# A change to a kernel

A Trainium2 kernel in raw Bass. Each change is traced through the code before it is run; then its result is given, and at the end why.

## The inputs

From the reference program:

~~~python
D_MODEL = 1024
BATCH = 1
SEQ = 1024
DEPTH = 1
DEC_BATCH = 8
DEC_SEQ = 8
PAST_LEN = 2048
PAGE_SIZE = 128
HEAD_DIM = 64
MLA_HEADS = 8
MLA_Q_RANK = 256
MLA_KV_RANK = 128
MLA_NOPE = 64
MLA_ROPE = 32
MLA_V = 64
DIL_HEADS = 8
DIL_PAIRS = ((128, 1), (512, 4), (2048, 16))
MAX_WINDOW = 2048
D_MIX = MLA_HEADS * MLA_V + DIL_HEADS * HEAD_DIM
IN_COLS = MLA_Q_RANK + MLA_KV_RANK + MLA_ROPE + 3 * DIL_HEADS * HEAD_DIM
D_FF = 2816
CONV_W = 3
ROPE_THETA = 10000.0
EPS = 1e-6
Q_BLOCK = 128
NEG = -1e30
MLA_SCALE = (MLA_NOPE + MLA_ROPE) ** -0.5
DIL_SCALE = HEAD_DIM ** -0.5
kernel_name = "hymba_mla_dilated_swa_convffn_step"
_drawn_inputs = setup_inputs
def setup_inputs(seed: int = 0) -> dict:
    key = jax.random.key(seed)
    ks = jax.random.split(key, 32)
    f32 = jnp.float32
    def nrm(k, shape, scale):
        return jax.random.normal(k, shape, f32) * scale
    def gain(k, shape):
        return 1.0 + 0.05 * jax.random.normal(k, shape, f32)
    n_pages = PAST_LEN // PAGE_SIZE
    n_pool = (DEC_BATCH * n_pages * 5) // 4
    w_buf = min(MAX_WINDOW, PAST_LEN)
    page_table = jax.random.permutation(ks[0], n_pool)[:DEC_BATCH * n_pages].reshape(DEC_BATCH, n_pages).astype(jnp.int32)
    return {
        "x_prompt": nrm(ks[1], (BATCH, SEQ, D_MODEL), 1.0),
        "x_sample": nrm(ks[2], (DEC_BATCH, DEC_SEQ, D_MODEL), 1.0),
        "cache_kv_latent": nrm(ks[3], (DEPTH, n_pool, PAGE_SIZE, MLA_KV_RANK), 1.0),
        "cache_k_rope": nrm(ks[4], (DEPTH, n_pool, PAGE_SIZE, MLA_ROPE), 1.0),
        "state_win_k": nrm(ks[5], (DEPTH, DEC_BATCH, w_buf, DIL_HEADS, HEAD_DIM), 1.0),
        "state_win_v": nrm(ks[6], (DEPTH, DEC_BATCH, w_buf, DIL_HEADS, HEAD_DIM), 1.0),
        "state_ffn_conv": nrm(ks[7], (DEPTH, DEC_BATCH, CONV_W - 1, D_FF), 1.0),
        "page_table": page_table,
        "g_attn": gain(ks[8], (DEPTH, D_MODEL)),
        "w_in": nrm(ks[9], (DEPTH, D_MODEL, IN_COLS), D_MODEL ** -0.5),
        "g_q_a": gain(ks[10], (DEPTH, MLA_Q_RANK)),
        "w_q_b": nrm(ks[11], (DEPTH, MLA_Q_RANK, MLA_HEADS * (MLA_NOPE + MLA_ROPE)), MLA_Q_RANK ** -0.5),
        "g_kv_a": gain(ks[12], (DEPTH, MLA_KV_RANK)),
        "w_uk": nrm(ks[13], (DEPTH, MLA_KV_RANK, MLA_HEADS * MLA_NOPE), MLA_KV_RANK ** -0.5),
        "w_uv": nrm(ks[14], (DEPTH, MLA_KV_RANK, MLA_HEADS * MLA_V), MLA_KV_RANK ** -0.5),
        "w_out": nrm(ks[15], (DEPTH, D_MIX, D_MODEL), D_MIX ** -0.5),
        "g_ffn": gain(ks[16], (DEPTH, D_MODEL)),
        "w_gate": nrm(ks[17], (DEPTH, D_MODEL, D_FF), D_MODEL ** -0.5),
        "w_up": nrm(ks[18], (DEPTH, D_MODEL, D_FF), D_MODEL ** -0.5),
        "conv_w": nrm(ks[19], (DEPTH, CONV_W, D_FF), CONV_W ** -0.5),
        "conv_b": nrm(ks[20], (DEPTH, D_FF), 0.01),
        "w_down": nrm(ks[21], (DEPTH, D_FF, D_MODEL), D_FF ** -0.5),
        "g_final": gain(ks[22], (D_MODEL,)),
    }
def setup_inputs(seed=0):
    import zlib
    import numpy as np
    out = dict(_drawn_inputs(seed))
    spreads = {}
    factors = {'cache_k_rope': 3.695, 'g_q_a': 8.0, 'conv_b': 8.0}
    for name, (base, spread) in spreads.items():
        noise = np.random.default_rng([zlib.crc32(name.encode()), seed]).standard_normal(out[name].shape)
        drawn = base * np.exp(spread * noise) if base else spread * noise
        out[name] = __import__('jax').numpy.asarray(drawn.astype(out[name].dtype))
    for name, factor in factors.items():
        out[name] = (out[name] * factor).astype(out[name].dtype)
    return out
~~~

## The kernel

This version passes the check below. Parts that the changes do not touch are left out, as marked.

~~~python
import concourse.bass as bass
from concourse import mybir
from contextlib import ExitStack
import numpy as np
F32 = mybir.dt.float32
F32R = mybir.dt.float32r
I32 = mybir.dt.int32
ALU = mybir.AluOpType
ACT = mybir.ActivationFunctionType
AX = mybir.AxisListType
P = 128
D_MODEL = 1024
SEQ = 1024
DEC_B = 8
DEC_T = 8
PAST = 2048
# ... lines 17 to 28 left out
HUGE = 3e38
# ... lines 30 to 34 left out
NT = PT + 1
NS = DEC_B * DEC_T
TOK = SEQ + NS
KC = D_MODEL // P
# ... lines 39 to 93 left out
class Step:
    last = False
    def __init__(self, n, half, odd):
        self.n, self.half, self.odd = n, half, odd
        self.first = isinstance(n, int) and n == 0
        self.second = isinstance(n, int) and n == 1
# ... lines 100 to 102 left out
    def of(n):
        step = Step(n, n // 2, n % 2)
        if n:
            step.back = Step.of(n - 1)
        return step
def staged(eng, prep, main, count=NT, lead=None):
    turns = (count - 2) // 2
    if lead is None:
        prep(Step.of(0))
        prep(Step.of(1))
    else:
        lead()
    main(Step.of(0))
    with eng.Fori(0, turns) as it:
        for u in range(2):
            here = Step(it * 2 + (1 + u), it + u, (1 + u) % 2)
            ahead = Step(it * 2 + (2 + u), it + 1, u)
            ahead.back = here
            prep(ahead)
            main(here)
    for n in range(2 * turns + 1, count):
        here, ahead = Step.of(n), Step.of(n + 1)
        here.last = n == count - 1
        if not here.last:
            ahead.last = n + 1 == count - 1
            prep(ahead)
        main(here)
def project(nc, sem, io):
    ctx = ExitStack()
    with ctx:
# ... lines 133 to 162 left out
        xms, xrs, cms, crs, half, eps = (st[:, a:b] for a, b in ((0, 1), (1, 2), (2, 4), (4, 6), (6, 8), (8, 10)))
# ... lines 164 to 166 left out
        S = {n: sem(n) for n in (
            "p_const wload0 wload1 wload2 wload3 xload0 xload1 rload0 rload1 w_hi w_lo p_half x_ms x_eps x_rs xn_ok xT_ps xT_hi xT_lo "
            "z0_ps z1_ps z2_ps z3_ps c_ms c_eps c_rs cn_ok cT_ps cT_hi cT_lo kr_a kr_ok d_a dq_ok dk_ok dv_ok "
            "q_ps q_nope q_a q_ok kv_ps k_nope k_rope v_ok "
            "o_c o_kr o_dq o_dk o_dv o_q o_k o_v sink").split()}
# ... lines 172 to 195 left out
        def _(sp):
            def load_x(t, src, rows=P):
                sp.dma_start(x[t.odd][0:rows, :], src).then_inc(S[f"xload{t.odd}"], 16)
            def load_rot(t, src, rows=P):
                sp.dma_start(rot[t.odd][0:rows, :], src).then_inc(S[f"rload{t.odd}"], 16)
            def load_w(n):
                if n >= SLOTS:
                    sp.wait_ge(S["w_lo"], n - SLOTS + 1)
# ... lines 204 to 263 left out
        def _(pool):
            nc.gpsimd.memset(half, -0.5).then_inc(S["p_half"], 1)
            nc.gpsimd.memset(eps, EPS).then_inc(S["p_half"], 1)
            pool.wait_ge(S["p_half"], 2)
            def rows_root(t):
                pool.wait_ge(S["x_ms"], t.n + 1)
                nc.gpsimd.tensor_tensor(xms, xms, eps[:, 0:1], ALU.add).then_inc(S["x_eps"], 1)
                pool.wait_ge(S["x_eps"], t.n + 1)
                nc.gpsimd.tensor_tensor(xrs, xms, half[:, 0:1], ALU.pow).then_inc(S["x_rs"], 1)
            def main(t):
                pool.wait_ge(S["c_ms"], t.n + 1)
                nc.gpsimd.tensor_tensor(cms, cms, eps, ALU.add).then_inc(S["c_eps"], 1)
# ... lines 276 to 279 left out
            def lead():
                rows_root(Step.of(0))
                rows_root(Step.of(1))
            staged(pool, lambda t: None, main, lead=lead)
        @block.scalar
        def _(act):
            def weights(a, b):
                for n in range(a, b):
                    act.wait_ge(S[f"wload{n % SLOTS}"], 16 * (n // SLOTS + 1))
                    nc.scalar.copy(flat(loads[n][1], n), slot(n)).then_inc(S["w_hi"], 1)
            def square(t):
                act.wait_ge(S[f"xload{t.odd}"], t.half * 16 + 16)
# ... lines 292 to 296 left out
            def prep(t):
                for i in range(2):
# ... lines 299 to 301 left out
                    nc.scalar.copy(xT_h[t.odd][:, 4 * i:4 * i + 4, :], xp[i][:]).then_inc(S["xT_hi"], 1)
            def main(t):
# ... lines 304 to 340 left out
            def lead():
                square(Step.of(0))
                weights(0, 4)
                prep(Step.of(0))
                weights(4, 8)
                square(Step.of(1))
                prep(Step.of(1))
                weights(8, len(loads))
            staged(act, prep, main, lead=lead)
        @block.vector
        def _(dve):
            def weights(a, b):
                for n in range(a, b):
                    dve.wait_ge(S["w_hi"], n + 1)
                    nc.vector.tensor_tensor(flat(loads[n][2], n), slot(n), flat(loads[n][1], n).bitcast(F32),
                                            ALU.subtract).then_inc(S["w_lo"], 1)
# ... lines 357 to 362 left out
            def prep(t):
# ... lines 364 to 379 left out
            def main(t):
# ... lines 381 to 391 left out
                dve.wait_ge(S[f"rload{t.odd}"], t.half * 16 + 16)
# ... lines 393 to 413 left out
            def lead():
                normalize(Step.of(0))
                weights(0, 4)
                prep(Step.of(0))
                weights(4, 8)
                normalize(Step.of(1))
                prep(Step.of(1))
                weights(8, len(loads))
            staged(dve, prep, main, lead=lead)
        @block.tensor
        def _(pe):
            def prep(t):
                if t.first:
                    pe.wait_ge(S["p_const"], 64)
                pe.wait_ge(S["xn_ok"], t.n + 1)
                for i in range(2):
                    if not t.first:
# ... lines 431 to 443 left out
            def group(t, g):
                c0, n = GROUPS[g]
                if t.first:
                    pe.wait_ge(S["w_lo"], need[g])
# ... lines 448 to 450 left out
                product(zp[g][:, 0:n], [(xT_h[t.odd][:, k, :], xT_l[t.odd][:, k, :], win_h[:, k, c0:c0 + n],
                                         win_l[:, k, c0:c0 + n]) for k in range(KC)], f"z{g}_ps")
            def main(t):
# ... lines 454 to 457 left out
                if not t.first:
# ... lines 459 to 464 left out
                if t.first:
                    pe.wait_ge(S["w_lo"], need["q"])
# ... lines 467 to 471 left out
                if t.first:
                    pe.wait_ge(S["w_lo"], need["kv"])
# ... lines 474 to 476 left out
            staged(pe, prep, main)
class Ring:
    def __init__(self, nc, sem, ps, tag, count):
        self.banks = [ps(f"{tag}_bank{i}", [P, 512]) for i in range(count)]
        self.S = {n: sem(f"{tag}_{n}") for n in ("bank_ps", "bank_hi", "bank_d", "bank_a")}
        self.use, self.by, self.free, self.high = {}, [], {}, {}
    def plan(self, turns, sides):
        used = {eng: [(e, sides[i].bank_use(e)) for i, e in turns[eng] if sides[i].bank_use(e)]
                for eng in ("tensor", "scalar", "vector")}
        self.by = [e for e, _ in used["tensor"]]
        self.use = {e: u for u, e in enumerate(self.by)}
        self.high = {e: n + 1 for n, e in enumerate(e for e, kind in used["scalar"] if kind == "hd")}
        self.free = {e: ("bank_a", n + 1) for n, e in enumerate(e for e, kind in used["scalar"] if kind == "a")}
        self.free |= {e: ("bank_d", n + 1) for n, e in enumerate(e for e, kind in used["vector"] if kind != "a")}
# ... lines 491 to 506 left out
class PromptSide:
    def __init__(self, nc, sem, sb, ps, io, kind, ring):
        self.nc, self.io, self.kind, self.ring = nc, io, kind, ring
# ... lines 510 to 530 left out
        self.S = {n: sem(t(n)) for n in (
            "table q_in0 q_in1 k_in0 k_in1 v_in k_lo k_ok v_hi v_lo neg_go exp recip norm o_ps o_a o_d o_out0 o_out1 sink").split()}
# ... lines 533 to 539 left out
    def plan(self):
        E = self.events = []
        def prep(n, what, f):
            for h in self.heads():
                E.append((("prep", n, what, h, f), 0.45))
# ... lines 545 to 550 left out
        prep(0, 0, 0)
        prep(0, 1, 0)
# ... lines 553 to 558 left out
        for k in range(self.STEPS):
# ... lines 560 to 566 left out
            if s == 0:
                if n:
                    pass
                else:
                    prep(0, 0, 1)
                prep(n, 1, 1)
# ... lines 573 to 576 left out
            if s == 5 and more:
                prep(n + 1, 0, 0)
                E.append((("split_v", n + 1), 0))
            if s == 6 and more:
                prep(n + 1, 1, 0)
# ... lines 582 to 592 left out
            if s == 7 and more:
                prep(n + 1, 0, 1)
# ... lines 595 to 598 left out
        for e, _ in E:
            if e[0] == "prep" and e[2] == 1:
# ... lines 601 to 603 left out
    def bank_use(self, e):
        return {"prep": "hd", "score": "d", "turn": "hd"}.get(e[0])
    def sync(self, sp, e):
        S, io, nc = self.S, self.io, self.nc
        what = e[0]
        if what in ("load_qk", "load_v"):
            n = e[1]
            rows = lambda ap: ap.rearrange("(j p) c -> p j c", p=P)
            c = slice(n * 2 * self.d, (n + 1) * 2 * self.d)
            cv = slice(n * 2 * HD, (n + 1) * 2 * HD)
            q, k, v = self.src
            if what == "load_qk":
                if n:
                    self.ring.ready(sp, ("prep", n - 1, 1, self.heads()[-1], 1))
                for f in range(2):
                    j = slice(4 * f, 4 * f + 4)
# ... lines 620 to 628 left out
        elif what == "store":
# ... lines 630 to 632 left out
            sp.dma_start(io["s_o"][self.row0 + n, :, f * 512:(f + 1) * 512], self.ot[:, f * 512:(f + 1) * 512])\
# ... lines 634 to 638 left out
        S, nc = self.S, self.nc
# ... lines 640 to 657 left out
    def scalar(self, act, e):
        S, R, nc = self.S, self.ring.S, self.nc
        if e[0] == "prep":
            _, n, what, h, f = e
            cols = slice(f * 512, f * 512 + 512)
# ... lines 663 to 666 left out
            if self.kind == 0:
                nc.scalar.copy(hi[0:QK, h, cols], bank[0:QK]).then_inc(R["bank_hi"], 1)
            else:
                for j in range(2):
                    src = bank[j * HD:(j + 1) * HD]
                    if what == 1:
                        nc.scalar.copy(self.kl[HD:P, j, cols], src).then_inc(S["sink"], 1)
                    nc.scalar.copy(hi[0:HD, j, cols], src).then_inc((S["sink"], R["bank_hi"])[j], 1)
        elif e[0] == "swap":
            _, n, f = e
            cols = slice(f * 512, f * 512 + 512)
            self.ring.done(act, ("prep", n, 1, 0, f))
            nc.scalar.copy(self.kl[0:HD, :, cols], self.kh[HD:P, :, cols]).then_inc(S["k_ok"], 1)
# ... lines 680 to 702 left out
    def vector(self, dve, e):
        S, R, nc = self.S, self.ring.S, self.nc
        if e[0] == "prep":
            _, n, what, h, f = e
            cols = slice(f * 512, f * 512 + 512)
            hi, lo, bank = (self.qh, self.kh)[what], (self.ql, self.kl)[what], self.ring.hi(dve, e)
            if self.kind == 0:
                nc.vector.tensor_tensor(lo[0:QK, h, cols], bank[0:QK], hi[0:QK, h, cols].bitcast(F32),
                                        ALU.subtract).then_inc(R["bank_d"], 1)
                return
            for j in range(2):
                nc.vector.tensor_tensor(hi[HD:P, j, cols], bank[j * HD:(j + 1) * HD],
                                        hi[0:HD, j, cols].bitcast(F32), ALU.subtract)\
# ... lines 716 to 755 left out
    def tensor(self, pe, e):
        S, R, nc = self.S, self.ring.S, self.nc
        if e[0] == "prep":
# ... lines 759 to 768 left out
        elif e[0] == "score":
            _, k, h, c = e
            n, s = divmod(k, PT)
            rows = slice(s * P, (s + 1) * P)
            c0, w = self.chunks(s)[c]
            cols = slice(c0, c0 + w)
            out = self.ring.take(pe, e)[:, 0:w]
            if s % 4 == 0 and h == 0 and c == 0:
                for what in range(2):
                    self.ring.done(pe, ("prep", n, what, self.heads()[-1], s // 4))
                if self.kind == 1:
                    pe.wait_ge(S["k_ok"], self.k_units["prep", n, 1, 0, s // 4])
            if self.kind == 0:
                r, terms = slice(0, QK), ((self.qh, self.kh), (self.qh, self.kl), (self.ql, self.kh))
            else:
                r, terms = slice(0, P), ((self.qh, self.kh), (self.qh, self.kl))
            for i, (x, y) in enumerate(terms):
                last = nc.tensor.matmul(out, x[r, h, rows], y[r, h, cols], start=(i == 0), stop=(i == len(terms) - 1))
# ... lines 787 to 797 left out
        elif e[0] == "value":
# ... lines 799 to 806 left out
            for u in range(self.units[s]):
                self.ring.done(pe, ("turn", k, u))
                for kb in range(2 * u, min(2 * u + 2, s + 1)):
                    for i, (x, y) in enumerate(((vh, self.ph), (vh, self.pl), (vl, self.ph))):
# ... lines 811 to 813 left out
class LatentSide:
    def __init__(self, nc, sem, sb, ps, io, prompt):
        self.nc, self.io = nc, io
# ... lines 817 to 847 left out
        self.S = {n: sem("m_" + n) for n in (
            "pages const q_in w_in new_in c_new0 c_new1 c_new2 qn_ok q3_h q3_l w_h w_l rw3_h rw3_l pre_h "
            "r3_h r3_l c_hi cs neg_go turn_go exp recip stored").split()}
# ... lines 851 to 857 left out
    def plan(self):
        B = DEC_B
        E = self.events = []
        early = self.early = [("setup",), ("load", 0, 0), ("load", 0, 1), ("load", 0, 2), ("load", 0, 3), ("pre_uk",), ("pre_qn",), ("pre_qr",), ("pre_new",),
                              ("pre_lat", 0), ("pre_lat", 1), ("rows", 0)]
        early += [("load", 1, i) for i in range(4)]
        for g in range(4 * B + 6):
            b, h = divmod(g, 4)
            if h == 3 and b + 2 < B:
                E.append((("load", b + 2, 0), 0))
            if h < 3 and 1 <= b and b + 1 < B:
                E.append((("load", b + 1, h + 1), 0))
# ... lines 870 to 899 left out
    def half(self, b):
        return slice(b % 2 * NS, b % 2 * NS + NS)
    def sync(self, sp, e):
        S, io = self.S, self.io
        if e[0] == "setup":
# ... lines 905 to 910 left out
            for i in range(2):
                sp.dma_start(self.fresh[i * NS:(i + 1) * NS, :], io["fresh"]).then_inc(S["const"], 16)
                sp.dma_start(self.fold[i * NS:(i + 1) * NS, :], io["ident"][0:NS, 0:NS]).then_inc(S["const"], 16)
            sp.wait_ge(S["pages"], 16)
        elif e[0] == "load":
# ... lines 916 to 936 left out
        elif e[0] == "final":
            self.ring.done(sp, e)
            sp.dma_start(io["s_o"].rearrange("k p t -> p k t")[:, 0:PAIRS, SEQ:TOK], self.oT[:]).then_inc(S["stored"], 16)
# ... lines 940 to 942 left out
        S, nc = self.S, self.nc
# ... lines 944 to 977 left out
        S, R, nc = self.S, self.ring.S, self.nc
# ... lines 979 to 1045 left out
    def vector(self, dve, e):
        S, R, nc = self.S, self.ring.S, self.nc
# ... lines 1048 to 1073 left out
        elif k in ("s", "s_new"):
# ... lines 1075 to 1077 left out
            if k == "s":
                src, tab, cols = bank[rows, :], self.zero[rows, 0:512], slice(512 * h, 512 * h + 512)
            else:
                src, tab, cols = bank[rows, 0:DEC_T], self.fresh[rows, :], slice(PAST, PAST + DEC_T)
            if e == ("s_new", 0):
                dve.wait_ge(S["const"], 64)
# ... lines 1084 to 1087 left out
            low, at = HUGE, 0
            if k == "s":
                self.ring.done(dve, ("s", e[1] - 1) if h else ("s_new", b))
                low, at = self.st[rows, h:h + 1], h + 1
            dve.sem_inc(S["neg_go"])
            nc.vector.tensor_tensor_reduce(out=self.pr[rows, cols], in0=src, in1=tab, scale=-MLA_SCALE, scalar=low,
                                           op0=ALU.add, op1=ALU.min, accum_out=self.st[rows, at:at + 1]).then_inc(R["bank_d"], 1)
# ... lines 1095 to 1108 left out
        elif k == "fold":
            b = e[1]
            t = slice(b * DEC_T, (b + 1) * DEC_T)
# ... lines 1112 to 1114 left out
    def tensor(self, pe, e):
        S, R, nc = self.S, self.ring.S, self.nc
        k = e[0]
        def product(out, terms):
            for i, (a, b) in enumerate(terms):
# ... lines 1120 to 1145 left out
        elif k == "pre_lat":
# ... lines 1147 to 1149 left out
            row = slice(j * HD, (j + 1) * HD)
# ... lines 1151 to 1169 left out
        elif k in ("s", "s_new"):
            b = e[1] // 4 if k == "s" else e[1]
            pair = slice(b - b % 2, b - b % 2 + 2)
# ... lines 1173 to 1180 left out
            else:
# ... lines 1182 to 1186 left out
                t = slice(b * DEC_T, (b + 1) * DEC_T)
                x, xl, y, out = self.cwT_h[:, t], self.cwT_l[:, t], self.rwT[:, t], bank[:, 0:DEC_T]
                product(out, ((qh, x), (qh, xl), (ql, x), (qr, y))).then_inc(R["bank_ps"], 1)
        elif k in ("p", "p_new"):
# ... lines 1191 to 1195 left out
            if k == "p":
                for j in range(8):
                    at = (8 * e[2] + j) * P
                    last = nc.tensor.transpose(bank[:, j * NS:(j + 1) * NS], self.pr[rows, at:at + P], one)
# ... lines 1200 to 1210 left out
        elif k == "fold":
            b = e[1]
            self.ring.done(pe, ("o", b))
            if b == 0:
                pe.wait_ge(S["const"], 64)
            product(bank[:, 0:NS], [(self.oe[:, i * P:(i + 1) * P], self.fold[:]) for i in range(2)])\
                .then_inc(R["bank_ps"], 1)
        elif k == "final":
            self.ring.done(pe, ("fold", DEC_B - 1))
            pe.wait_ge(S["w_l"], 1)
            for h in range(HEADS):
                cols = slice(h // 2 * P, h // 2 * P + P)
                last = product(bank[:, h * NS:(h + 1) * NS], ((self.wuv_h[:, cols], self.ol_h[:, h]),
                                                                (self.wuv_h[:, cols], self.ol_l[:, h]),
                                                                (self.wuv_l[:, cols], self.ol_h[:, h])))
            last.then_inc(R["bank_ps"], 1)
def weave(sides, spans):
    timed = []
    for i, (side, (a, b)) in enumerate(zip(sides, spans)):
        for n, e in enumerate(side.early if i else ()):
# ... lines 1231 to 1236 left out
def turns_of(order, later):
    return {eng: [x for _, x in sorted(((n + later.get(eng, {}).get((x[0], x[1][0]), 0), x) for n, x in enumerate(order)),
                                       key=lambda at: at[0])]
            for eng in ("sync", "gpsimd", "scalar", "vector", "tensor")}
LATENT_LATER = {
    "gpsimd": {(0, "over"): 8, (0, "split_v"): 11},
    "scalar": {(0, "exp"): 1, (0, "out"): 4, (0, "prep"): -1, (0, "turn"): -2, (1, "cT"): 2, (1, "exp"): 5,
        (1, "final"): 8, (1, "p"): -1, (1, "pre_qr"): 8, (1, "pre_uk"): -3, (1, "setup"): 5},
    "vector": {(0, "out"): -1, (0, "prep"): 1, (0, "score"): -1, (1, "cT"): 4, (1, "fold"): 3, (1, "p"): 1,
        (1, "s"): 2, (1, "s_new"): 1, (1, "setup"): 9},
    "tensor": {(0, "prep"): -1, (0, "turn"): -2, (1, "cT"): 2, (1, "final"): 5, (1, "fold"): 1, (1, "o"): -1,
        (1, "p"): 3},
}
DILATED_LATER = {
    "gpsimd": {(1, "v_split"): -15},
    "scalar": {(0, "exp"): 3, (0, "out"): 4, (0, "prep"): -3, (0, "swap"): 5, (1, "exp"): 3, (1, "fold"): 2,
        (1, "k_turn"): -1, (1, "q_block"): -4},
    "vector": {(0, "over"): -3, (0, "score"): -1, (1, "pre"): 3, (1, "score"): 1, (1, "value"): 2},
    "tensor": {(0, "prep"): -5, (0, "turn"): -2, (0, "value"): 2, (1, "k_turn"): -1, (1, "score"): 1},
# ... lines 1256 to 1289 left out
class WindowSide:
    def __init__(self, nc, sem, sb, ps, io, prompt):
        self.nc, self.io = nc, io
# ... lines 1293 to 1311 left out
        self.S = {n: sem("w_" + n) for n in (
            "const q_in k_in0 k_in1 k_in2 k_new0 k_new1 k_new2 v_in0 v_in1 v_new0 v_new1 pads neg_go turn_go "
            "qb s_ps s_free exp recip v_hi v_ok o_ps o_ok stored").split()}
        self.plan()
    KEYS = ((96, 96, 96, 96), (96 + DEC_T, 96, 96, 96), (P, P, P, P))
    AT = (0, 384, 776)
# ... lines 1318 to 1349 left out
    def half(self, b):
        return slice(b % 2 * NS, b % 2 * NS + NS)
# ... lines 1352 to 1361 left out
    def sync(self, sp, e):
        S, io = self.S, self.io
        if e[0] == "setup":
            sp.dma_start(self.q[:], io["s_dq"][SEQ:TOK, :]).then_inc(S["q_in"], 16)
        elif e[0] == "pre":
            for i in range(2):
                sp.dma_start(self.window[i * NS:(i + 1) * NS, :], io["window"]).then_inc(S["const"], 16)
                sp.dma_start(self.own[i * NS:(i + 1) * NS, :], io["own"]).then_inc(S["const"], 16)
            sp.dma_start(self.fold[:], io["fold"]).then_inc(S["const"], 16)
# ... lines 1371 to 1380 left out
        elif e[0] == "final":
            self.ring.done(sp, ("fold", DEC_B - 1))
            sp.dma_start(io["s_o"].rearrange("k p t -> p k t")[:, PAIRS:, SEQ:TOK], self.oT[:]).then_inc(S["stored"], 16)
# ... lines 1384 to 1386 left out
        S, nc = self.S, self.nc
# ... lines 1388 to 1406 left out
    def scalar(self, act, e):
        S, R, nc = self.S, self.ring.S, self.nc
# ... lines 1409 to 1411 left out
        elif e[0] == "q_block":
# ... lines 1413 to 1418 left out
            for qb, qT in ((self.qb_h[b % 2], self.qT_h), (self.qb_l[b % 2], self.qT_l)):
                block = qb[:, b % 2 * NS:].rearrange("p (i n) -> p i n", i=PAIRS)
                for i in range(2):
                    r = slice(i * HD, (i + 1) * HD)
# ... lines 1423 to 1436 left out
        elif e[0] == "p_turn":
# ... lines 1438 to 1440 left out
            t, n, r = ((slice(0, 8), 8, FAR_ROWS + DEC_T), (slice(8, 12), 4, P))[i]
# ... lines 1442 to 1447 left out
    def vector(self, dve, e):
        S, R, nc = self.S, self.ring.S, self.nc
# ... lines 1450 to 1459 left out
        elif e[0] == "score":
# ... lines 1461 to 1466 left out
            cols = slice(self.AT[u], self.AT[u] + w)
            dve.wait_ge(S["s_ps"], g + 1)
            if g == 3:
                dve.wait_ge(S["const"], 80)
# ... lines 1471 to 1477 left out
            nc.vector.tensor_tensor_reduce(
                out=self.pr[rows, cols], in0=self.SC[rows, 0:w], in1=self.window[rows, cols], scale=-DIL_SCALE,
                scalar=low, op0=ALU.add, op1=ALU.min, accum_out=self.st[rows, u:u + 1]).then_inc(S["s_free"], 1)
        elif e[0] == "p_turn":
# ... lines 1482 to 1488 left out
            t, n, r = ((slice(0, 8), 8, FAR_ROWS + DEC_T), (slice(8, 12), 4, P))[i]
# ... lines 1490 to 1501 left out
    def tensor(self, pe, e):
        S, R, nc = self.S, self.ring.S, self.nc
# ... lines 1504 to 1510 left out
        elif e[0] == "k_turn":
# ... lines 1512 to 1518 left out
            at = 0
            for t, n in enumerate(self.KEYS[u]):
                last = nc.tensor.transpose(bank[:, at:at + n], self.k[m % 3][0:n, t, i * P:(i + 1) * P], self.ident[0:n, 0:n])
                at += n
            last.then_inc(R["bank_ps"], 1)
        elif e[0] == "score":
# ... lines 1525 to 1533 left out
            x = slice(i * P, (i + 1) * P)
            qh, ql = self.qb_h[b % 2], self.qb_l[b % 2]
            for n, (a, k) in enumerate(((qh, self.kT_h), (qh, self.kT_l), (ql, self.kT_h))):
# ... lines 1537 to 1539 left out
        elif e[0] == "p_turn":
# ... lines 1541 to 1544 left out
            for t in range((8, 4)[i]):
                u = 2 if i else t // 4
                at = self.AT[u] + sum(self.KEYS[u][:t % 4])
                n = P if i else FAR_ROWS + DEC_T
                last = nc.tensor.transpose(bank[0:n, t * NS:(t + 1) * NS], self.pr[rows, at:at + n], self.ident[rows, rows])
            last.then_inc(R["bank_ps"], 1)
        elif e[0] == "value":
# ... lines 1552 to 1557 left out
            for t, n in enumerate(self.KEYS[u]):
# ... lines 1559 to 1573 left out
        ps = lambda n, s: ctx.enter_context(nc.psum_tensor(n, s, F32))
        ring = Ring(nc, sem, ps, "l", 5)
        prompt = PromptSide(nc, sem, sb, ps, io, 1, ring)
        sample = WindowSide(nc, sem, sb, ps, io, prompt)
        sides = (prompt, sample)
        turns = turns_of(weave(sides, ((0, 1), (0.04, 0.97))), DILATED_LATER)
        ring.plan(turns, sides)
        block = ctx.enter_context(nc.Block())
        @block.sync
        def _(sp):
            for i, e in turns["sync"]:
                sides[i].sync(sp, e)
            for side in sides:
                side.sync_end(sp)
        @block.gpsimd
        def _(pool):
            for i, e in turns["gpsimd"]:
                sides[i].gpsimd(pool, e)
        @block.scalar
        def _(act):
            for i, e in turns["scalar"]:
                sides[i].scalar(act, e)
        @block.vector
        def _(dve):
            for i, e in turns["vector"]:
                sides[i].vector(dve, e)
        @block.tensor
        def _(pe):
            for i, e in turns["tensor"]:
                sides[i].tensor(pe, e)
def output_projection(nc, sem, io):
    acc, hT_h, hT_l = io["acc"], io["hT_h"], io["hT_l"]
    ctx = ExitStack()
    with ctx:
        sb = lambda n, s, d=F32: ctx.enter_context(nc.sbuf_tensor(n, s, d))
        ps = lambda n, s: ctx.enter_context(nc.psum_tensor(n, s, F32))
        wh = sb("o_wh", [P, KC, D_MODEL], F32R)
        wl = sb("o_wl", [P, KC, D_MODEL], F32R)
# ... lines 1612 to 1617 stand in the diff
        ident = io["ident_sb"]
        st = sb("o_st", [P, 4])
        ms, rs, half, eps = (st[:, i:i + 1] for i in range(4))
# ... lines 1621 to 1642 stand in the diff
                load(Step(n, None, None), bass.ds(n * P, P), P)
            load(Step.of(PT), slice(SEQ, TOK), NS)
        @block.gpsimd
        def _(pool):
            nc.gpsimd.memset(half, -0.5).then_inc(S["c_half"], 1)
            nc.gpsimd.memset(eps, EPS).then_inc(S["c_half"], 1)
            pool.wait_ge(S["c_half"], 2)
            def main(t):
                pool.wait_ge(S["ms"], t.n + 1)
                nc.gpsimd.tensor_tensor(ms, ms, eps, ALU.add).then_inc(S["eps"], 1)
                pool.wait_ge(S["eps"], t.n + 1)
                nc.gpsimd.tensor_tensor(rs, ms, half, ALU.pow).then_inc(S["rs"], 1)
            main(Step.of(0))
            with pool.Fori(1, NT) as n:
                main(Step(n, None, None))
# ... lines 1658 to 1667 stand in the diff
                    act.wait_ge(S["x_ps"], t.n * 2)
                    act.wait_ge(S["rs"], t.n)
                nc.scalar.activation(hn, acc[:, bass.ds(t.n, 1), :].rearrange("p a d -> p (a d)"), ACT.Square,
                                     scale=D_MODEL ** -0.5, accum_out=ms).then_inc(S["ms"], 1)
                if not ends(t):
                    split(t.after_next())
                for i in range(2):
                    act.wait_ge(S["x_ps"], t.n * 2 + (i + 1))
                    n = P if not t.last else NS
# ... lines 1677 to 1693 stand in the diff
                    dve.wait_ge(S["x_in"], 32)
                    dve.wait_ge(S["const"], 16)
                    dve.wait_ge(S["pad"], 1)
                dve.wait_ge(S["m_ps"], t.n + 1)
                h = acc[:, bass.ds(t.n, 1), :].rearrange("p a d -> p (a d)")
                nc.vector.tensor_tensor(h, mp[t.odd][:], h, ALU.add).then_inc(S["h_ok"], 1)
                dve.wait_ge(S["rs"], t.n + 1)
                nc.vector.scalar_tensor_tensor(out=hn, in0=h, scalar=rs, in1=g[:], op0=ALU.mult,
                                               op1=ALU.mult).then_inc(S["hn_ok"], 1)
                if not ends(t):
                    split(t.after_next())
                for i in range(2):
                    dve.wait_ge(S["x_hi"], t.n * 2 + (i + 1))
                    n = P if not t.last else NS
                    cols = bass.ds(t.n * P, n)
                    nc.vector.tensor_tensor(hT_l[:, 4 * i:4 * i + 4, cols], xp[i][:, :, 0:n],
                                            hT_h[:, 4 * i:4 * i + 4, cols].bitcast(F32),
# ... lines 1711 to 1737 stand in the diff
                    if not t.first:
                        pe.wait_ge(S["x_lo"], t.n * 2 - (1 - i))
# ... lines 1740 to 1746 stand in the diff
    COEF = DEC_B * (CONV_W - 1) + CONV_W + 1
    LASTS = (DEC_B + 1) * (CONV_W - 1)
    ITER = FC // 2
    MAIN = 832
    REST, SAMPLE = TOK - MAIN, SEQ - MAIN
    ctx = ExitStack()
    with ctx:
        sb = lambda n, s, d=F32: ctx.enter_context(nc.sbuf_tensor(n, s, d))
        ps = lambda n, s: ctx.enter_context(nc.psum_tensor(n, s, F32))
        w_raw = {n: sb(f"f_{n}raw", [P, KC, P]) for n in "gu"}
        w_hi = {n: sb(f"f_{n}h", [P, KC, P], F32R) for n in "gu"}
        w_lo = {n: sb(f"f_{n}l", [P, KC, P], F32R) for n in "gu"}
        d_raw = sb("f_draw", [P, 2, D_MODEL])
        d_hi = sb("f_dh", [P, 2, D_MODEL], F32R)
        d_lo = sb("f_dl", [P, 2, D_MODEL], F32R)
        a_hi = sb("f_ah", [P, 2, PAD], F32R)
        a_lo = sb("f_al", [P, 2, PAD], F32R)
        gc = sb("f_gc", [P, TOK])
        sg = sb("f_sg", [P, TOK])
        gx = sb("f_gx", [P, DEC_B, DEC_T + CONV_W - 1])
        rows = sb("f_rows", [COEF, D_FF])
        coef = sb("f_coef", [P, FC, COEF])
        lasts = sb("f_lasts", [P, FC, LASTS])
        g = sb("f_g", [P, D_MODEL])
        ident = io["ident_sb"]
        st = sb("f_st", [P, 2 * NT + 2])
        ms, rs = ([st[:, a * NT + t:a * NT + t + 1] for t in range(NT)] for a in range(2))
        half, eps = st[:, 2 * NT:2 * NT + 1], st[:, 2 * NT + 1:2 * NT + 2]
        gp, up = ps("f_gp", [P, SEQ]), ps("f_up", [P, SEQ])
        gsp, usp = ps("f_gsp", [P, 512]), ps("f_usp", [P, 512])
        dp = [ps(f"f_dp{i}", [P, 512]) for i in range(2)]
        S = {n: sem("f_" + n) for n in (
            "const rows g_in u_in d_in g_hi u_hi d_hi g_lo u_lo d_lo g_ps u_ps d_ps coef_ps coef copied gx_ok tap1 conv "
            "conv_s1 conv_s silu mul_s mul a_hi a_lo d_add pad c_half ms eps rs y_ok out out0 out1 last_ps last_ev sink").split()}
        DT = NT * 2
        block = ctx.enter_context(nc.Block())
        taps = DEC_B * (CONV_W - 1)
        def sweep(eng, first, body, end, tail):
            first(0)
# ... lines 1786 to 1790 left out
        def _(sp):
            wsrc = {"g": io["w_gate"].rearrange("(k p) n -> p k n", p=P), "u": io["w_up"].rearrange("(k p) n -> p k n", p=P)}
            def load(n, f, start=False):
                if not start:
                    sp.wait_ge(S[n + "_lo"], f)
                sp.dma_start(w_raw[n][:], wsrc[n][:, :, bass.ds(f * P, P)]).then_inc(S[n + "_in"], 16)
# ... lines 1797 to 1801 left out
            load("g", 0, True)
            load("u", 0, True)
            sp.dma_start(g[:], io["g_final"].partition_broadcast(P)).then_inc(S["const"], 16)
# ... lines 1805 to 1807 left out
            def body(i, start=False):
                load("g", i * 2 + 1)
                load("u", i * 2 + 1)
                load_d(i, start)
                load("g", i * 2 + 2)
                load("u", i * 2 + 2)
            def end(i):
                load("g", i * 2 + 1)
                load("u", i * 2 + 1)
# ... lines 1817 to 1830 left out
        def _(pool):
            nc.gpsimd.memset(half, -0.5).then_inc(S["c_half"], 1)
            nc.gpsimd.memset(eps, EPS).then_inc(S["c_half"], 1)
            for c in range(2):
                for a in (a_hi, a_lo):
                    nc.gpsimd.memset(a[:, c, TOK:PAD].bitcast(F32), 0.0).then_inc(S["pad"], 1)
            def split(n, f):
                pool.wait_ge(S[n + "_hi"], f + 1)
                nc.gpsimd.tensor_tensor(w_lo[n][:], w_raw[n][:], w_hi[n][:].bitcast(F32), ALU.subtract)\
                    .then_inc(S[n + "_lo"], 1)
# ... lines 1841 to 1848 left out
            def body(i):
                split("g", i * 2 + 1)
                split("u", i * 2 + 1)
                split_d(i)
                move(i)
                split("g", i * 2 + 2)
                split("u", i * 2 + 2)
            def first(i):
                split("g", 0)
                split("u", 0)
                body(0)
            def end(i):
                split("g", i * 2 + 1)
                split("u", i * 2 + 1)
                split_d(i)
            def tail(i):
                for t in range(NT):
                    pool.wait_ge(S["ms"], t + 1)
                    nc.gpsimd.tensor_tensor(ms[t], ms[t], eps, ALU.add).then_inc(S["eps"], 1)
                    pool.wait_ge(S["eps"], t + 1)
                    nc.gpsimd.tensor_tensor(rs[t], ms[t], half, ALU.pow).then_inc(S["rs"], 1)
            sweep(pool, first, body, end, tail)
        @block.scalar
        def _(act):
            def high(n, f):
                act.wait_ge(S[n + "_in"], f * 16 + 16)
                nc.scalar.copy(w_hi[n][:], w_raw[n][:]).then_inc(S[n + "_hi"], 1)
# ... lines 1876 to 1911 left out
            def first(i):
# ... lines 1913 to 1925 left out
            def tail(i):
                for t in range(NT):
# ... lines 1928 to 1930 left out
                    nc.scalar.activation((gc, sg)[t % 2][:, 0:D_MODEL], acc[:, t, :], ACT.Square, scale=D_MODEL ** -0.5,
                                         accum_out=ms[t]).then_inc(S["ms"], 1)
# ... lines 1933 to 1938 left out
            sweep(act, first, body, end, tail)
        @block.vector
        def _(dve):
# ... lines 1942 to 1949 left out
            def chunk(i, c, down):
# ... lines 1951 to 1955 left out
                for w, d, s in ((w1, 1, "tap1"), (w0, 2, "conv")):
                    if s == "conv":
                        dve.wait_ge(S["tap1"], f + 1)
                    for src, at, n, done in ((gp, d, MAIN, "sink"), (gsp, MAIN + d, SAMPLE - d, s)):
                        y = gc[:, at:at + n]
# ... lines 1961 to 1984 left out
            def tail(i):
                def last(t):
                    dve.wait_ge(S["rs"], t + 1)
                    nc.vector.scalar_tensor_tensor(out=(gc, sg)[t % 2][:, 0:D_MODEL], in0=acc[:, t, :], scalar=rs[t],
# ... lines 1989 to 1993 left out
            dve.wait_ge(S["const"], 16)
            sweep(dve, pair(False), pair(True), pair(True), tail)
        @block.tensor
        def _(pe):
            def product(n, f):
# ... lines 1999 to 2004 left out
                for k in range(KC):
                    for i, (w, x) in enumerate(((w_hi, hT_h), (w_hi, hT_l), (w_lo, hT_h))):
                        s, e = k == 0 and i == 0, k == KC - 1 and i == 2
# ... lines 2008 to 2011 left out
            def down(i):
                pe.wait_ge(S["a_lo"], i * 2)
                pe.wait_ge(S["d_lo"], i)
                for t in range(NT):
                    for h in range(2):
# ... lines 2017 to 2019 left out
                        for c in range(2):
                            for j, (a, w) in enumerate(((a_hi, d_hi), (a_hi, d_lo), (a_lo, d_hi))):
# ... lines 2022 to 2025 left out
            def first(i):
                pe.wait_ge(S["const"], 16)
                pe.wait_ge(S["rows"], 48)
                pe.wait_ge(S["pad"], 4)
# ... lines 2030 to 2054 left out
            first(0)
# ... lines 2056 to 2061 left out
def hybrid_decoder_step(nc, io):
    with ExitStack() as ctx:
        io = {**io, "ident_sb": ctx.enter_context(nc.sbuf_tensor("ident_sb", [P, P], F32)), "moved": ctx.enter_context(nc.semaphore("moved")), "moves": 16 * 2 * MOVES}
        for phase in PHASES:
            if phase is output_projection:
                io["acc"] = ctx.enter_context(nc.sbuf_tensor("acc", [P, NT, D_MODEL], F32))
                for n in ("hT_h", "hT_l"):
                    io[n] = ctx.enter_context(nc.sbuf_tensor(n, [P, KC, TOK], F32R))
# ... lines 2070 to 2104 left out
_SCRATCH = {
    "s_dq": (TOK, HW), "s_q": (TOK, HEADS * QK), "s_k": (SEQ, HEADS * QK), "s_v": (SEQ, HW),
    "s_o": (KC, P, TOK),
# ... lines 2108 to 2114 left out
    arrays, io = {}, {}
# ... lines 2116 to 2119 left out
        io[name] = ap.rearrange(_VIEWS[name]) if name in _VIEWS else ap
    for name, shape in _OUTS:
        ap = nc.dram_tensor(f"out_{name}", shape, F32, kind="ExternalOutput").ap()
        io[name] = ap.rearrange(_VIEWS[name])
    for name, shape in _SCRATCH.items():
        io[name] = nc.dram_tensor(f"scratch_{name}", shape, F32, kind="Internal").ap()
# ... lines 2126 to 2128 left out
~~~

## The check

Each version is built for the chip and then run in the instruction-level simulator with its race detector on. The run must end, and the outputs must be finite and agree with the reference within bounds. A version can fail by a data race, a semaphore race, a deadlock, NaN or inf, wrong values, a read of memory that it has not written, or a refusal by the build. The simulator fills memory that was never written with NaN and refuses most reads of bytes that still belong to an earlier tile. The race detector takes semaphore waits and drains, with what follows from them, as order. Queue order serves between TensorE's matmuls and transposes, except in the row-tile case below; on another engine it does not order a compute instruction's write after an earlier compute instruction's read, whatever the distance. It also counts as data races, when nothing orders them, two engines on one PSUM bank and 32-partition quadrant, reads included; two matmuls from different row tiles of one tiling mode into one bank and quadrant; and two Pool instructions in which different Q7 cores both read or both write the same 16 partitions, the cores being counted from each operand's start partition. A wait on an engine's compute instruction covers its earlier compute instructions. Most reads of SBUF or PSUM bytes last written under another tensor's name are refused, padding included.

## Change 1, to the kernel above

~~~diff
--- before.py
+++ after.py
@@ -1612,6 +1612,7 @@
         work = sb("o_work", [P, 2, D_MODEL])
         stage = work[:, 0, :].rearrange("p (k t) -> p k t", k=KC)
         hn = work[:, 1, :]
+        second = hn.rearrange("p (k t) -> p k t", k=KC)
         oT_h = [sb(f"o_th{i}", [P, KC, P], F32R) for i in range(2)]
         oT_l = [sb(f"o_tl{i}", [P, KC, P], F32R) for i in range(2)]
         g = sb("o_g", [P, D_MODEL])
@@ -1621,22 +1622,23 @@
         mp = [ps(f"o_m{i}", [P, D_MODEL]) for i in range(2)]
         xp = [ps(f"o_x{i}", [P, 4, P]) for i in range(2)]
         S = {n: sem("o_" + n) for n in (
-            "const x_in w_in0 w_in1 w_in2 w_in3 w_in4 w_in5 w_in6 w_in7 t_in w_hi w_lo t_hi t_lo m_ps h_ok ms eps rs hn_ok x_ps x_hi x_lo c_half pad").split()}
+            "const x_in w_in0 w_in1 w_in2 w_in3 w_in4 w_in5 w_in6 w_in7 t_in t_in1 w_hi w_lo t_hi t_lo m_ps h_ok ms eps rs hn_ok x_ps x_hi x_lo c_half pad").split()}
         ends = lambda t: isinstance(t.n, int) and t.n > NT - 3
         block = ctx.enter_context(nc.Block())
         @block.sync
         def _(sp):
             w = io["w_out"].rearrange("(k p) n -> p k n", p=P)
             def load(t, cols, n):
-                if not t.first:
+                if not t.first and not t.second:
                     sp.wait_ge(S["t_lo"], t.n)
-                sp.dma_start(stage[:, :, 0:n], io["s_o"].rearrange("k p t -> p k t")[:, :, cols]).then_inc(S["t_in"], 16)
+                sp.dma_start((second if t.second else stage)[:, :, 0:n], io["s_o"].rearrange("k p t -> p k t")[:, :, cols])\
+                    .then_inc(S["t_in1" if t.second else "t_in"], 16)
             load(Step.of(0), slice(0, P), P)
+            load(Step.of(1), slice(P, 2 * P), P)
             for k in range(KC):
                 sp.dma_start(acc[:, k, :], w[:, k, :]).then_inc(S[f"w_in{k}"], 16)
             sp.dma_start(g[:], io["g_ffn"].partition_broadcast(P)).then_inc(S["const"], 16)
             sp.dma_start(acc[0:NS, PT, :], io["x_sample"]).then_inc(S["x_in"], 16)
-            load(Step.of(1), slice(P, 2 * P), P)
             sp.wait_ge(S["w_lo"], KC)
             sp.dma_start(acc[:, 0:PT, :], io["x_prompt"].rearrange("(t p) d -> p t d", p=P)).then_inc(S["x_in"], 16)
             with sp.Fori(2, PT) as n:
@@ -1658,10 +1660,13 @@
         @block.scalar
         def _(act):
             def split(t):
-                act.wait_ge(S["t_in"], t.n * 16 + 16)
+                if t.second:
+                    act.wait_ge(S["t_in1"], 16)
+                else:
+                    act.wait_ge(S["t_in"], 16 if t.first else t.n * 16)
                 if not t.first and not t.second:
                     act.wait_ge(S["m_ps"], t.n - 1)
-                nc.scalar.copy(oT_h[t.odd][:], stage).then_inc(S["t_hi"], 1)
+                nc.scalar.copy(oT_h[t.odd][:], second if t.second else stage).then_inc(S["t_hi"], 1)
             def main(t):
                 act.wait_ge(S["h_ok"], t.n + 1)
                 if not t.first:
@@ -1677,17 +1682,17 @@
                     nc.scalar.copy(hT_h[:, 4 * i:4 * i + 4, bass.ds(t.n * P, n)], xp[i][:, :, 0:n]).then_inc(S["x_hi"], 1)
             def lead():
                 split(Step.of(0))
+                split(Step.of(1))
                 for k in range(KC):
                     act.wait_ge(S[f"w_in{k}"], 16)
                     nc.scalar.copy(wh[:, k, :], acc[:, k, :]).then_inc(S["w_hi"], 1)
-                split(Step.of(1))
             staged(act, lambda t: None, main, lead=lead)
         @block.vector
         def _(dve):
             nc.vector.memset(acc[NS:P, PT, :], 0.0).then_inc(S["pad"], 1)
             def split(t):
                 dve.wait_ge(S["t_hi"], t.n + 1)
-                nc.vector.tensor_tensor(oT_l[t.odd][:], stage, oT_h[t.odd][:].bitcast(F32),
+                nc.vector.tensor_tensor(oT_l[t.odd][:], second if t.second else stage, oT_h[t.odd][:].bitcast(F32),
                                         ALU.subtract).then_inc(S["t_lo"], 1)
             def main(t):
                 if t.first:
@@ -1711,27 +1716,41 @@
                                             ALU.subtract).then_inc(S["x_lo"], 1)
             def lead():
                 split(Step.of(0))
+                split(Step.of(1))
                 for k in range(KC):
                     dve.wait_ge(S["w_hi"], k + 1)
                     nc.vector.tensor_tensor(wl[:, k, :], acc[:, k, :], wh[:, k, :].bitcast(F32),
                                             ALU.subtract).then_inc(S["w_lo"], 1)
-                split(Step.of(1))
             staged(dve, lambda t: None, main, lead=lead)
         @block.tensor
         def _(pe):
+            def part(t, k, c):
+                cols = slice(c * 512, c * 512 + 512)
+                for i, (a, b) in enumerate(((oT_h, wh), (oT_h, wl), (oT_l, wh))):
+                    last = nc.tensor.matmul(mp[t.odd][:, cols], a[t.odd][:, k, :], b[:, k, cols],
+                                            start=(k == 0 and i == 0), stop=(k == KC - 1 and i == 2))
+                return last
             def prep(t):
                 pe.wait_ge(S["t_lo"], t.n + 1)
-                if not t.first and not t.second:
-                    pe.wait_ge(S["h_ok"], t.n - 1)
+                pe.wait_ge(S["h_ok"], t.n - 1)
                 for c in range(2):
-                    cols = slice(c * 512, c * 512 + 512)
                     for k in range(KC):
-                        if t.first and c == 0:
+                        last = part(t, k, c)
+                last.then_inc(S["m_ps"], 1)
+            LAG = 3
+            def lead():
+                for k in range(KC + LAG):
+                    for t, at in ((Step.of(0), k), (Step.of(1), k - LAG)):
+                        if not 0 <= at < KC:
+                            continue
+                        if at == 0:
+                            pe.wait_ge(S["t_lo"], t.n + 1)
+                        if t.first:
                             pe.wait_ge(S["w_lo"], k + 1)
-                        for i, (a, b) in enumerate(((oT_h, wh), (oT_h, wl), (oT_l, wh))):
-                            last = nc.tensor.matmul(mp[t.odd][:, cols], a[t.odd][:, k, :], b[:, k, cols],
-                                                    start=(k == 0 and i == 0), stop=(k == KC - 1 and i == 2))
-                last.then_inc(S["m_ps"], 1)
+                        for c in range(2):
+                            last = part(t, at, c)
+                        if at == KC - 1:
+                            last.then_inc(S["m_ps"], 1)
             def main(t):
                 pe.wait_ge(S["hn_ok"], t.n + 1)
                 for i in range(2):
@@ -1740,7 +1759,7 @@
                     for k in range(4):
                         last = nc.tensor.transpose(xp[i][:, k, :], hn[:, (4 * i + k) * P:(4 * i + k + 1) * P], ident[:])
                     last.then_inc(S["x_ps"], 1)
-            staged(pe, prep, main)
+            staged(pe, prep, main, lead=lead)
 def gated_mlp(nc, sem, io):
     acc, hT_h, hT_l = io["acc"], io["hT_h"], io["hT_l"]
     PAD = NT * P
~~~

### Trace

1. The hunks, in order.
- Hunk 1: `second` is a new view of `hn`, which is `work[:, 1, :]`, shaped [P, KC, P].
- Hunk 2: new semaphore `t_in1`. `load(1)` goes to `second` with no wait, right after `load(0)`. Its old place after `x_sample` is removed.
- Hunk 3: ACT `split` waits `t_in1` for tile 1, 16 for tile 0 and `t.n * 16` for the rest. The copy source is `second` for tile 1.
- Hunk 4: ACT lead runs `split(1)` before the weights. DVE `split` takes the same source.
- Hunk 5: DVE lead runs `split(1)` before the weights. PE gets `part`, a `prep` without first-tile cases, and a `lead` that interleaves tiles 0 and 1 with `LAG = 3`, over the four banks of `mp[0]` and `mp[1]`.
- Hunk 6: `staged(pe, prep, main, lead=lead)`.

2. View legality and size. `work` is [P, 2, 1024], so `work[:, 1, :]` is 1024 contiguous floats. `rearrange("p (k t) -> p k t", k=8)` gives t = 128, the same form as `stage`. No bytes are added. Reads through `second` and `hn` are under one tensor name. The first load covers `[:, :, 0:128]`, all 1024 floats, so neither split of tile 1 reads unwritten bytes.

3. Is DRAM `s_o` ready for the earlier `load(1)`? The prompt stores are `io["s_o"][self.row0 + n, :, f * 512:(f + 1) * 512]`. Columns 128 to 255 come from the f = 0 stores, as do columns 0 to 127, which `load(0)` already takes at the start of this block with no wait. The sample `final` stores touch only columns from SEQ up. Thus `load(1)` depends on exactly the stores `load(0)` depends on, and the block boundary before both is the same.

4. Semaphore arithmetic of `t_in`. Increments come from loads 0, 2, 3, ..., 8. After load 0 it is 16, after load 2 it is 32, after load 5 it is 80, after load 8 it is 128. ACT waits 16 (tile 0), 32 (tile 2), 80 (tile 5) and 128 (tile 8). All match. `t_in1` receives 16 once and is waited at 16.
Could two loads in flight mix on `t_in`? Load 2 waits `t_lo >= 2`, after both splits, hence after the wait at 16. Load 3 waits `t_lo >= 3`, after `split(2)`, which consumed 32. Load 8 waits `t_lo >= 8`, after `split(7)`. One DMA at a time counts on `t_in`, and tile 1 has its own semaphore, which is what the Trainium skill's DMA page asks for in-flight slots.

5. Stage reuse. Load 2 overwrites `stage`, read by ACT `split(0)` and DVE `split(0)`. `t_lo >= 2` is incremented by DVE after `t_hi >= 2`, so both engines' reads are covered. In the Fori, `Step(n, None, None)` has `first` and `second` False because `n` is not an int, so it takes `stage`, `t_in` and the wait. `Step.of(8)` likewise. Closed.

6. Does anything overwrite `hn` while tile 1 is still in it? The first writer after the DMA is ACT's `nc.scalar.activation(hn, ..., ACT.Square ...)` in `main(0)`. It comes after `act.wait_ge(S["h_ok"], t.n + 1)`, value 1. DVE increments `h_ok` in its `main(0)`, after its whole lead, including `split(1)`, whose `second` read is an earlier instruction of that engine. That read itself waited `t_hi >= 2`, ACT's copy from `second`. So ACT's write after its own earlier read is ordered through DVE, not merely by queue, and the DVE read is ordered too. The DMA write precedes through `t_in1 >= 16`.
DVE's own write of `hn` follows `rs >= 1`, hence `ms`, hence that Square. Closed.
Later tiles never return to `second`: the steps passed to `split` in the mains start at 2.

7. `oT` buffers. ACT `split(2)` writes `oT_h[0]` after `m_ps >= 1`. In the new PE lead, which tile increments `m_ps` first? Tile 0 has `at == 7` at k = 7; tile 1 has it at k = 10. So value 1 is tile 0 and value 2 is tile 1. PE matmuls complete in program order by the TensorE page, so value 1 covers all reads of `oT_h[0]` and `oT_l[0]`. Tile 1 reads at k = 8 to 10 use index 1 only. `split(3)` waits `m_ps >= 2`. DVE writes `oT_l[0]` after `t_hi >= 3`, behind the same wait.

8. PE lead by hand. k = 0: tile 0 waits `t_lo >= 1`, `w_lo >= 1`, does both c. k = 3: tile 0 waits `w_lo >= 4`, then tile 1 with at = 0 waits `t_lo >= 2` and reads weight chunk 0, already covered. k = 7: tile 0 at 7 waits `w_lo >= 8`, tile 1 at 4. k = 8: tile 0 fails `0 <= at < KC`; tile 1 at 5, and no wait is needed. k = 10: tile 1 at 7, `m_ps` becomes 2. `w_lo` is incremented by DVE after `w_hi`, so `wh` is covered along with `wl`.

9. PSUM flags. `start=(k == 0 and i == 0)` with `at` passed as `k`: each 512-column half is 2048 bytes, one bank. Four groups are open at once, in four different banks, two per `mp` tensor. The skill's PSUM page says a `first_mm` clears only its own bank and quadrants, so each start is harmless to the others. Each group gets 24 matmuls, with `stop` on the last one. Bank conflict: DVE `main(0)` reads `mp[0]` after `m_ps >= 1`, perhaps while PE still writes `mp[1]`; these are different banks. Both halves of tile 0 are finished at that increment.

10. `prep` after the lead. `staged` with `lead` calls no `prep` for 0 or 1. Turns = 3: ahead is 2 to 7 in the loop, then 8. `prep(2)` waits `t_lo >= 3`, `h_ok >= 1` before starting `mp[0]`; `prep(5)` waits `h_ok >= 4` for `mp[1]`; `prep(8)` waits `h_ok >= 7`, where tile 6 last used `mp[0]`. The unconditional wait is what those tiles had before. The `w_lo` waits moved to the lead, and the lead reached 8.

11. Is a cycle formed? ACT and DVE leads now need load 1 before any weight. SP issues loads 0, 1 and the weight loads unconditionally. ACT `split(1)` needs only `t_in1`; DVE needs `t_hi >= 2`; PE at k = 3 needs `t_lo >= 2`, which DVE gives before any `w_lo`. SP waits `w_lo >= KC`, which does not depend on PE. Then `x_prompt` lands, DVE `main(0)` sees `x_in >= 32` and `m_ps >= 1`. `split(2)` on ACT follows `h_ok >= 1`, and load 2 needs `t_lo >= 2` only. No cycle.

12. Weight staging in `acc`. The `x_prompt` overwrite still waits `w_lo >= 8`, which covers DVE reads and, through `w_hi`, ACT reads. The move of `split(1)` ahead of the weights removes nothing here.

13. Semaphore budget. The printed lists give 53 + 49 + 49 + 26 + 40 plus `moved`, 218; one more is 219 if none are reused. The `sem` helper and any block semaphores are left out.

14. Forecast: nothing found fails. The riskiest new access is the unguarded tile 1 load into the bytes of `hn` with ACT's later Square over them; it is closed by `act.wait_ge(S["h_ok"], t.n + 1)` together with DVE's `t_hi` wait in `split(1)`. The version should pass.

Verdict before the run: it passes the check (chance of passing: 95 in 100).

### Result

The version passed the check. It also gave the right result on a Trainium2 chip.

## Why change 1 passed

A near version failed with a semaphore race:

~~~text
SemaphoreRace: Activation (I-14871) waits for semaphore $127 o_t_in >= 16, which can be met by SP (I-14817) (incremented it to 16) and also by SP (I-14818) (incremented it to 32): on hardware the wait may pass after either.
~~~

From that version to this one:

~~~diff
--- before.py
+++ after.py
@@ -1623,5 +1623,5 @@
         xp = [ps(f"o_x{i}", [P, 4, P]) for i in range(2)]
         S = {n: sem("o_" + n) for n in (
-            "const x_in w_in0 w_in1 w_in2 w_in3 w_in4 w_in5 w_in6 w_in7 t_in w_hi w_lo t_hi t_lo m_ps h_ok ms eps rs hn_ok x_ps x_hi x_lo c_half pad").split()}
+            "const x_in w_in0 w_in1 w_in2 w_in3 w_in4 w_in5 w_in6 w_in7 t_in t_in1 w_hi w_lo t_hi t_lo m_ps h_ok ms eps rs hn_ok x_ps x_hi x_lo c_half pad").split()}
         ends = lambda t: isinstance(t.n, int) and t.n > NT - 3
         block = ctx.enter_context(nc.Block())
@@ -1632,5 +1632,6 @@
                 if not t.first and not t.second:
                     sp.wait_ge(S["t_lo"], t.n)
-                sp.dma_start((second if t.second else stage)[:, :, 0:n], io["s_o"].rearrange("k p t -> p k t")[:, :, cols]).then_inc(S["t_in"], 16)
+                sp.dma_start((second if t.second else stage)[:, :, 0:n], io["s_o"].rearrange("k p t -> p k t")[:, :, cols])\
+                    .then_inc(S["t_in1" if t.second else "t_in"], 16)
             load(Step.of(0), slice(0, P), P)
             load(Step.of(1), slice(P, 2 * P), P)
@@ -1660,5 +1661,8 @@
         def _(act):
             def split(t):
-                act.wait_ge(S["t_in"], t.n * 16 + 16)
+                if t.second:
+                    act.wait_ge(S["t_in1"], 16)
+                else:
+                    act.wait_ge(S["t_in"], 16 if t.first else t.n * 16)
                 if not t.first and not t.second:
                     act.wait_ge(S["m_ps"], t.n - 1)
~~~

The easiest place to break was the completion count of the two input loads that SP now issues back to back with nothing between them. In this version they count on different semaphores: `.then_inc(S["t_in1" if t.second else "t_in"], 16)`. ACT waits `t_in1` at 16 for tile 1, and `16 if t.first else t.n * 16` on `t_in` for the others.

The near version put both loads on `t_in` and waited `t.n * 16 + 16`. Its message says the wait `o_t_in >= 16` can be met by SP (I-14817) and also by SP (I-14818), which raises the count to 32. These are the loads of tiles 0 and 1, likely in that order. Tile 0's split could therefore start on completions that belong partly to tile 1, before `stage` had landed.

The message shows the rule for two DMAs that raise one semaphore: an increment that a wait did not count must be ordered after the wait or after the increment that the wait counted, and here tile 1's was ordered after neither. The Trainium skill's DMA page gives the hardware reason: engines finish independently, so two DMAs in flight on one semaphore can fill each other's count. Later loads on `t_in` stay single because each waits `t_lo >= t.n`, after the previous split has consumed its own load.

The trace in hindsight. The forecast was right. Step 4 decided it: after tile 0, `t_in` goes 16, 32, ..., 128, the waits match, and tile 1 has its own semaphore. It also gave the reason that the near version's message confirms. Recounted: eight loads on `t_in`, 80 after tile 5, three loop turns, 24 matmuls per bank group, and 218 printed semaphores before the change.



Step 3 relied partly on the phase boundary, whose lines are left out, and step 13 on the left-out `sem` helper. The passing run settles both for the checker. It also bears out steps 6 and 9 on the reuse of `hn` and the four open PSUM groups. The chip run gave the right result as well.

To carry over. When a change issues a second DMA before the first one's count has been waited on, check that the two raise different semaphores or that every wait on a shared one counts both, and recount every later wait threshold on the old one.
